# A change to a kernel

A Trainium2 kernel in raw Bass. Each change is traced through the code before it is run; then its result is given, and at the end why.

## The inputs

From the reference program:

~~~python
D_MODEL = 1024
BATCH = 1
SEQ = 256
DEPTH = 2
HEAD_DIM = 64
DIL_GROUPS = ((128, 1), (512, 4), (2048, 16))
HEADS_PER_DIL_GROUP = 4
N_HEADS_A = HEADS_PER_DIL_GROUP * len(DIL_GROUPS)
N_HEADS_B = 6
N_HEADS_C = 6
N_HEADS = N_HEADS_A + N_HEADS_B + N_HEADS_C
MIX_WIDTH = N_HEADS * HEAD_DIM
WIDTH_A = HEADS_PER_DIL_GROUP * HEAD_DIM
WIDTH_B = N_HEADS_B * HEAD_DIM
WIDTH_C = N_HEADS_C * HEAD_DIM
ROPE_DIM = HEAD_DIM // 4
ROPE_THETA = 500000.0
MOBA_BLOCK = 256
MOBA_TOPK = 3
MOBA_QCHUNK = 32
SB_QBLOCK = 128
D_FF = 4 * D_MODEL
N_BRANCHES = 3
NORM_EPS = 1e-6
IN_COLS = 3 * MIX_WIDTH + N_BRANCHES * D_MODEL
GRID_W = 64
CTX_LEN = 256
MIX_WIDTH_2 = D_MODEL
GROUP_WIDTH = MIX_WIDTH_2 // 2
N_Q_HEADS = GROUP_WIDTH // HEAD_DIM
N_KV_HEADS = N_Q_HEADS // 4
KV_WIDTH = N_KV_HEADS * HEAD_DIM
HYENA_WIDTH = GROUP_WIDTH
HYENA_ORDER = 2
HYENA_SHORT_CONV = 3
HYENA_EMB = 33
HYENA_HIDDEN = 64
HYENA_DECAY_TARGET = 1e-2
HYENA_SHORT_DECAY_PCT = 0.3
Q_BLOCK = 128
def setup_inputs(seed=0):
    out = dict(first_inputs(seed))
    for name, value in second_inputs(seed + 1).items():
        if name != "x":
            out[name + "_2"] = value
    return out
def setup_inputs(seed=0):
    import zlib
    import numpy as np
    out = dict(_drawn_inputs(seed))
    spreads = {}
    factors = {'glob_q_norm_2': 8.0,
     'glob_k_norm_2': 8.0,
     'hy_conv_b_2': 2.932,
     'win_q_norm_2': 8.0,
     'win_k_norm_2': 8.0,
     'win_sink_2': 8.0,
     'nat_q_norm_2': 8.0,
     'nat_k_norm_2': 8.0,
     'nat_rpb_2': 36.111}
    for name, (base, spread) in spreads.items():
        noise = np.random.default_rng([zlib.crc32(name.encode()), seed]).standard_normal(out[name].shape)
        drawn = base * np.exp(spread * noise) if base else spread * noise
        out[name] = jnp.asarray(drawn.astype(out[name].dtype))
    for name, factor in factors.items():
        out[name] = (out[name] * factor).astype(out[name].dtype)
    return out
~~~

## The kernel

This version passes the check below. Parts that the changes do not touch are left out, as marked.

~~~python
import math
from contextlib import ExitStack
import numpy as np
import concourse.bass as bass
from concourse import mybir
F32 = mybir.dt.float32
F32R = mybir.dt.float32r
ACT = mybir.ActivationFunctionType
ALU = mybir.AluOpType
AX_X = mybir.AxisListType.X
P = 128
SEQ = 256
D = 1024
KD = D // P
TILES = SEQ // P
DH = 64
SCALE = DH ** -0.5
EPS = 1e-6
NEG = -1e30
LAYERS = 2
# ... lines 21 to 27 left out
FF = 4096
CTX = 256
T4 = (SEQ + CTX) // P
N4 = T4 * P
QH = 8
# ... lines 33 to 38 left out
NA_ROWS, NA_COLS, GRID_W = 8, 16, 64
ROWS = SEQ // GRID_W
# ... lines 41 to 46 left out
HALF, QUARTER = 2048, 1024
SLOTS = 4
SPLITS = 4
BANKS = 8
ANY_BANK = tuple(range(BANKS))
ATTENTION_BANKS = (0, 1, 2, 3, 4)
GATE_BANKS = (5, 6, 7)
MASKS = 4
# ... lines 55 to 65 stand in the diff
    c = {"ident": np.eye(P, dtype=f)}
    c["tri"] = (i[:, None] >= i[None, :]).astype(f)
# ... lines 68 to 116 left out
def units_of_block1():
    soft = [("A", s, t) for s in range(N_A) for t in range(TILES)]
    soft += [("B", b, t) for b in range(N_B) for t in range(TILES)]
    return soft + [("C", c, 0) for c in range(N_C)]
def units_of_block2(layer):
    if layer == 0:
# ... lines 123 to 136 stand in the diff
class Signal:
    def __init__(self, sem, keys):
        self.sem = sem
        self.value = {k: n + 1 for n, k in enumerate(keys)}
        self.count = 0
    def at(self, *key):
        return self.sem, self.value[key]
    def by(self, *key):
        self.count += 1
        assert self.value[key] == self.count, (self.sem, key)
        return self.sem, self.count
class Steps:
    def __init__(self, eng, sem):
        self.eng, self.sem, self.n, self.last = eng, sem, 0, None
# ... lines 151 to 158 left out
def two_blocks(nc, A, C, out):
    ctx = ExitStack()
    with ctx:
        def sb(name, shape):
            return ctx.enter_context(nc.sbuf_tensor(name, shape, F32))
        def sem(name):
            return ctx.enter_context(nc.semaphore(name))
        raw = sb("raw", [P, SLOTS, HALF])
        w_high = ctx.enter_context(nc.sbuf_tensor("w_high", [P, SPLITS, QUARTER], F32R))
        w_low = ctx.enter_context(nc.sbuf_tensor("w_low", [P, SPLITS, QUARTER], F32R))
        X = sb("X", [P, T4, D])
        ident = sb("ident", [P, P])
        ones = sb("ones", [P, P])
        rope_a = sb("rope_a", [P, TILES, ROPE])
        g_cols = sb("g_cols", [P, 3, LAYERS, KD])
        stat = sb("stat", [P, 4, 4, 8])
        nstat = sb("nstat", [P, 4, 64])
        small = sb("small", [P, 64])
        rope_b = sb("rope_b", [P, TILES, DH])
        eps_col = sb("eps_col", [P, 2])
# ... lines 179 to 192 stand in the diff
        acts_r = nc.alloc_sbuf_tensor_at("acts_r", [P, acts_cols], F32R, offset=arena_at + 4 * scores_cols)
        hidden_r = nc.alloc_sbuf_tensor_at("hidden_r", [P, 2 * FF // P * SEQ], F32R,
                                           offset=arena_at + 4 * (scores_cols + acts_cols))
        rel_rows = nc.dram_tensor("rel_rows", (GRID_W, QH * REL_R, GRID_W), F32, kind="Internal").ap()
        def carve(at, *shape, of=arena, start=0):
            n = int(np.prod(shape))
            assert at[0] + n <= arena_cols, (at[0] + n)
            v = of[:, at[0] - start:at[0] - start + n]
            at[0] += n
            if len(shape) == 2:
                v = v.rearrange("p (a b) -> p a b", a=shape[0])
            elif len(shape) == 3:
                v = v.rearrange("p (a b c) -> p a b c", a=shape[0], b=shape[1])
            elif len(shape) == 4:
                v = v.rearrange("p (a b c d) -> p a b c d", a=shape[0], b=shape[1], c=shape[2])
            return v
        at = [0]
# ... lines 210 to 215 stand in the diff
        oT = carve(at, 2, KD, SEQ, of=acts_r, start=base)
        qkv_at = at[0]
# ... lines 218 to 220 left out
        at = [qkv_at + 2 * FF // P * SEQ]
# ... lines 222 to 226 left out
        gates = carve([qkv_at], TILES, 3, D)
        uT = carve([qkv_at], 2, FF // P, SEQ, of=hidden_r, start=qkv_at)
        xn1 = carve([qT_at], TILES, D)
        rope_tmp = carve([qT_at + 4 * D], 4, TILES, ROT, ROPE // 2)
        merged = carve([qT_at + 2 * D], TILES, D)
        gated = carve([qT_at + 4 * D], 2, 512)
# ... lines 233 to 241 stand in the diff
        hT2 = carve(at, 2, KD, N4, of=acts_r, start=base)
        q_at = at[0]
# ... lines 244 to 259 left out
        at = [base]
        Z = carve(at, T4, HY)
# ... lines 262 to 266 left out
        at = [q_at]
# ... lines 268 to 287 left out
        at = [base + 8 * D]
# ... lines 289 to 319 left out
        half_loaded = [sem(f"half_loaded{s}") for s in range(SLOTS)]
# ... lines 321 to 325 left out
        context_loaded = sem("context_loaded")
        first_loaded = sem("first_loaded")
        rope_loaded = sem("rope_loaded")
# ... lines 329 to 335 stand in the diff
        tables_loaded = sem("tables_loaded")
        w3_loaded = sem("w3_loaded")
# ... lines 338 to 355 left out
        qk_roped = Signal(sem("qk_roped"), [(l, j) for l in range(LAYERS) for j in range(2)])
# ... lines 357 to 359 left out
        merged_ready = Signal(sem("merged_ready"), [(l, c) for l in range(LAYERS) for c in range(2)])
# ... lines 361 to 363 left out
        cond_ready_s = Signal(cond_ready, [("sum",), ("done",)])
        ada_ready = Signal(sem("ada_ready"), [(l,) for l in range(LAYERS)])
# ... lines 366 to 375 left out
        probs_ready = Signal(sem("probs_ready"), [k for k in softs if kinds[k] != "G"])
# ... lines 377 to 379 left out
        cond_exp = Signal(sem("cond_exp"), [(0,)])
# ... lines 381 to 383 left out
        silu_exp = Signal(sem("silu_exp"), [(l, c) for l in range(LAYERS) for c in range(8)])
        gates_of = [(l, n) for l in range(LAYERS) for n in range(6 * TILES)]
        gate_logged = Signal(sem("gate_logged"), gates_of)
        gates_ready = Signal(sem("gates_ready"), gates_of)
        gate_exponent = Signal(sem("gate_exponent"), gates_of)
        up_ready = Signal(sem("up_ready"), [(l, m) for l in range(LAYERS) for m in range(16)])
# ... lines 390 to 394 left out
        HALVES = half_list()
        half_at = {k: n for n, k in enumerate(HALVES)}
# ... lines 397 to 400 left out
        half_used = {}
# ... lines 402 to 405 left out
        def bank(*key):
            return banks[number[key][0]]
        def filled(*key):
            b, n = number[key]
            return bank_filled[b], n + 1
        def emptied(*key):
            b, n = number[key]
            return bank_emptied[b], n + 1
        def x_group(name, l, t, c):
# ... lines 415 to 426 stand in the diff
            key = quarters[n]
            h, q = half_at[key[:4]], key[4]
            width = 512 if key[0] == "in2" and key[2] == 1 else QUARTER
            return raw[:, h % SLOTS, q * width:(q + 1) * width], w_high[:, n % SPLITS, 0:width], w_low[:, n % SPLITS, 0:width]
        class Splits:
            def __init__(self, one):
                self.one, self.n = one, 0
            def due(self, *key, ahead=0):
                p = position[key] + ahead
                while self.n < len(quarters) and (self.n < SPLITS or position[self.n - SPLITS] <= p):
                    self.one(self.n)
                    self.n += 1
        block = ctx.enter_context(nc.Block())
        @block.tensor
        def _(pe):
            mm, tr = nc.tensor.matmul, nc.tensor.transpose
            counts = {"used": 0, "order": 0}
            def open_bank(*key, among=ANY_BANK):
                b = min(among, key=lambda x: opened[x])
                number[key] = (b, uses[b])
                if uses[b]:
                    pe.wait_ge(bank_emptied[b], uses[b])
                uses[b] += 1
                opened[b] = max(opened) + 1
                return banks[b]
            def close_bank(ins, *key):
                ins.then_inc(filled(*key)[0], 1)
                counts["order"] += 1
                position[key] = counts["order"]
# ... lines 456 to 487 left out
            def tokens_by_features(slab, name, acts, tiles, width=512, among=ANY_BANK, ready=None):
                group = (name,) + slab[1:]
                o = {}
                for k in range(KD):
# ... lines 492 to 496 left out
                    for t in tiles:
# ... lines 498 to 504 left out
                        if k % 2 and t == tiles[-1]:
                            end_quarter(key, ins, *(group + (t,) if k == KD - 1 else ()))
                        yield
            def run(steps):
                for _ in steps:
                    pass
            def advance(steps, n):
# ... lines 512 to 546 stand in the diff
                        key = turned.pop(0)
                        j, b = key[2], key[3]
                        pe.wait_ge(*qk_roped.at(l, j))
                        o = open_bank(*key)
# ... lines 551 to 593 left out
                def second(u):
                    kind, h, t = U[u]
                    if kind == "C":
                        pe.wait_ge(*stick_summed.at(l, u))
                        sp = PT[:, u % 2, 384:768]
# ... lines 599 to 633 left out
                U = units_of_block1()
                filler = gate_groups()
                for u in range(len(U) + 2):
                    ended_in[(l, "at")] = []
                    if u < len(U):
                        scores(u)
# ... lines 640 to 647 stand in the diff
                for u in range(len(U)):
                    pe.wait_ge(*emptied("o", l, u))
                for b in range(4):
                    o = open_bank("oT", l, b)
                    for m in range(4):
# ... lines 653 to 659 stand in the diff
                    for b in range(2 * c, 2 * c + 2):
                        o = open_bank("mT", l, b)
                        for m in range(4):
                            k, t = 2 * b + m // 2, m % 2
                            ins = tr(o[:, m * P:(m + 1) * P], merged[:, t, k * P:(k + 1) * P], ident[:, :])
                        close_bank(ins, "mT", l, b)
# ... lines 666 to 672 stand in the diff
                        br = [k in ks for ks in kinds_k].index(True)
                        if c == 0:
# ... lines 675 to 680 left out
                        for t in range(TILES):
                            group = ("y", l, c, t, br)
                            first, end = k == kinds_k[br][0], k == kinds_k[br][-1]
                            if first:
                                open_bank(*group)
                            ins = product(bank(*group)[:, :], tiles_of(oT)(k, t), (wh[:, k % 2, :], wl[:, k % 2, :]), first, end)
                            if end:
                                close_bank(ins, *group)
                        if k % 2:
# ... lines 690 to 698 stand in the diff
                        key = ("up", l, m // 2, m % 2, j)
                        wh, wl = (w.rearrange("p (k n) -> p k n", k=KD) for w in split(*key))
                        for k in range(KD):
# ... lines 702 to 709 left out
                for k in range(FF // P):
                    key = ("down", l, k // 4, k // 2 % 2, k % 2)
                    wh, wl = split(*key)
                    if k % 2 == 0:
                        pe.wait_ge(*up_ready.at(l, k // 2))
# ... lines 715 to 802 left out
            def turn_outputs(l):
                for u in range(len(units_of_block2(l))):
                    pe.wait_ge(*emptied("o", 2 + l, u))
                for b in range(4):
                    o = open_bank("oT", 2 + l, b)
                    for m in range(4):
                        if l == 0:
                            src = o2_tok[:, m, b * P:(b + 1) * P]
                        else:
                            k = 2 * (b % 2) + m // 2
                            src = (o3_tok, y3_tok)[b // 2][:, m % 2, k * P:(k + 1) * P]
                        ins = tr(o[:, m * P:(m + 1) * P], src, ident[:, :])
                    close_bank(ins, "oT", 2 + l, b)
            def out2(l, tiles, first, second, ready=None):
# ... lines 817 to 826 stand in the diff
                    yield from feature_groups(0, j, N4)
# ... lines 828 to 944 left out
        def _(act):
            run = Steps(act, scalar_step)
            A_ = nc.scalar.activation
# ... lines 948 to 967 left out
            def round_weights(n):
                src, high, _ = raw_quarter(n)
                act.wait_ge(*half_is_loaded(half_at[quarters[n][:4]]))
# ... lines 971 to 973 left out
            splits = Splits(round_weights)
# ... lines 975 to 983 left out
            def norm_evacuate(n, which, l):
                for b in range(4):
                    splits.due("hT", n, b)
                    act.wait_ge(*filled("hT", n, b))
                    for kk in range(2):
                        k = 2 * b + kk
                        ins = A_(hT[:, 0, k, :], bank("hT", n, b)[:, kk * SEQ:(kk + 1) * SEQ], ACT.Copy,
                                 scale=g_cols[:, which, l, k:k + 1])
# ... lines 992 to 1002 left out
            for l in range(LAYERS):
# ... lines 1004 to 1008 left out
                for c in range(9):
# ... lines 1010 to 1013 left out
                    for t in range(TILES):
# ... lines 1015 to 1021 stand in the diff
                    if u >= 2:
                        act.wait_ge(*filled("o", l, u - 2))
                    if kind == "C":
                        act.wait_ge(*emptied("p", l, u, 0))
                        run(A_(PT[:, u % 2, 0:384], S[:, u % 2, 384:768], ACT.Exp, scale=SCALE), stick_weights.by(l, u))
# ... lines 1027 to 1042 left out
                copied, logs, done, ready = [], [], [], 0
                def copy_gate(key):
                    _, _, c, t = key
# ... lines 1046 to 1113 left out
                for m in range(16):
                    splits.due("up", l, m)
                    if m >= 2:
                        act.wait_ge(*up_ready.at(l, m - 2))
                    act.wait_ge(*filled("up", l, m))
# ... lines 1119 to 1124 left out
            def modulated_evacuate(n, l):
                for k in range(KD):
# ... lines 1127 to 1130 left out
                    for s in range(2):
                        cols = slice(s * SEQ, (s + 1) * SEQ)
                        ins = A_(hT2[:, 0, k, cols], bank("hT", n, k)[:, cols], ACT.Identity,
                                 scale=gain[:, k, s:s + 1], bias=ada_t[:, l, k, s:s + 1])
# ... lines 1135 to 1156 left out
            def attention2(l):
                U = units_of_block2(l)
                for u in range(len(U) + 2):
# ... lines 1160 to 1164 left out
                    if u < len(U):
# ... lines 1166 to 1168 left out
                        if kind == "G":
# ... lines 1170 to 1172 left out
                            run(A_(S[:, u % 2, 0:n], bank("s", 2, u)[:, 0:n], ACT.Exp, bias=stat[:, u % 4, 1, 0:1],
                                   scale=SCALE, accum_out=stat[:, u % 4, 2, 0:1]), emptied("s", 2, u))
# ... lines 1175 to 1178 left out
                    if u >= 2:
                        kind, h, t = U[u - 2]
                        dst = {"G": o2_tok, "W": o3_tok, "N": y3_tok}[kind]
# ... lines 1182 to 1187 left out
            act.wait_ge(context_loaded, 16)
# ... lines 1189 to 1218 left out
            for c in range(8):
                if c % 2:
                    dst = (Z, G1)[c // 4][:, :, c % 4 * P:(c % 4 + 1) * P]
# ... lines 1222 to 1266 left out
        def _(dve):
# ... lines 1268 to 1289 left out
            def subtract_high(n):
                src, high, low = raw_quarter(n)
                dve.wait_ge(high_ready, n + 1)
                run(V.tensor_tensor(low, src, high.bitcast(F32), ALU.subtract), (split_ready, n + 1))
            splits = Splits(subtract_high)
# ... lines 1295 to 1297 left out
            def norm_evacuate(n, which, l):
                for b in range(4):
                    splits.due("hT", n, b)
                    dve.wait_ge(*high_done["hT", n, b])
                    for kk in range(2):
                        k = 2 * b + kk
# ... lines 1304 to 1337 stand in the diff
                            splits.due("qkv", l, c, t)
                            dve.wait_ge(*emptied("qkv", l, c, t))
                    if l + j == 0:
                        dve.wait_ge(rope_loaded, 16)
                        dve.wait_ge(rel_stored, 16)
                    h3 = ROPE // 2
                    for t in range(TILES):
# ... lines 1345 to 1355 left out
                        run(V.tensor_tensor(x2, r[2], r[3], ALU.add), qk_roped.by(l, j) if t else None)
                    run.settle()
                for n in range(0, 12, 2):
                    j, b = n // 6, n % 6
                    splits.due("qT", l, j, b)
# ... lines 1361 to 1373 stand in the diff
                    if U[u][0] != "C":
                        st = stat[:, u % 4, :, :]
# ... lines 1376 to 1387 left out
                for u in range(len(U) + 1):
# ... lines 1389 to 1421 left out
                            emptied("p", l, u - 1, 0))
                    splits.due("s", l, min(u, len(U) - 1))
# ... lines 1424 to 1431 stand in the diff
                            dve.wait_ge(*emptied("s", l, u))
                            if u >= 2:
                                dve.wait_ge(*filled("o", l, u - 2))
                            run(V.tensor_scalar(sp, S[:, u % 2, 0:384], 0.0, None, ALU.max))
                            run.settle()
                            dve.wait_ge(*softplus_part.at(l, u))
                            run(V.scalar_tensor_tensor(out=sp, in0=S[:, u % 2, 384:768], scalar=1.0 / SCALE, in1=sp,
                                                       op0=ALU.mult, op1=ALU.add), stick_summed.by(l, u))
                gate_exponents(6 * TILES)
                for b in range(4):
                    splits.due("oT", l, b)
                    dve.wait_ge(*filled("oT", l, 3))
                    dve.wait_ge(*high_done["oT", l, b])
# ... lines 1445 to 1451 stand in the diff
                        dve.wait_ge(*high_done["mT", l, b])
                        k = slice(2 * b, 2 * b + 2)
                        run(V.tensor_tensor(hT[:, 1, k, :], bank("mT", l, b)[:, :].rearrange("p (a n) -> p a n", a=2),
                                            hT[:, 0, k, :].bitcast(F32), ALU.subtract), emptied("mT", l, b))
                dve.wait_ge(*gates_ready.at(l, 6 * TILES - 1))
                run.settle()
                for c in range(2):
                    cols = slice(c * 512, (c + 1) * 512)
                    for br in range(3):
                        for t in range(TILES):
# ... lines 1462 to 1464 left out
                            dst = merged[:, t, cols] if br == 0 else gated[:, t, :]
# ... lines 1466 to 1473 left out
                def add_to_x(name, n):
                    for t in range(TILES):
                        for c in range(2):
                            key = x_group(name, l, t, c)
                            splits.due(*key)
                            dve.wait_ge(*filled(*key))
                            x = X[:, t, c * 512:(c + 1) * 512]
                            run(V.tensor_tensor(x, x, bank(*key)[:, :], ALU.add), emptied(*key))
                    run.settle()
# ... lines 1483 to 1496 stand in the diff
                    dve.wait_ge(*high_done["up", l, m])
                    run(V.tensor_tensor(v, t, t, ALU.mult))
                    run.settle()
                    k = slice(2 * m, 2 * m + 2)
                    run(V.tensor_tensor(uT[:, 1, k, :], v.rearrange("p (a n) -> p a n", a=2), uT[:, 0, k, :].bitcast(F32),
                                        ALU.subtract), up_ready.by(l, m))
# ... lines 1503 to 1508 left out
            def modulation(l):
                run.settle()
                b = ada_bias[:, l, :].unsqueeze(2).to_broadcast([P, ADA, 2])
                run(V.tensor_tensor(ada_t[:, l], ada_t[:, l], b, ALU.add))
                run.settle()
                run(V.tensor_scalar(gain[:, :, :], ada_t[:, l, KD:2 * KD, :], 1.0, None, ALU.add))
                run.settle()
                g = g_cols[:, 2, l, :].unsqueeze(2).to_broadcast([P, KD, 2])
                run(V.tensor_tensor(gain[:, :, :], gain[:, :, :], g, ALU.mult), ada_ready.by(l))
# ... lines 1518 to 1581 left out
            def silu_finish(l, key):
                c = key[2] - HY_CH
                n, dst = (N4, (ag, hg)) if l == 0 else (SEQ, (wgT, ngT))
# ... lines 1585 to 1648 left out
            def add_gated(l, n, tiles, gate_b):
                for c in range(2):
                    for t in tiles:
# ... lines 1652 to 1657 left out
                        run.settle()
                        run(V.tensor_tensor(X[:, t, cols], X[:, t, cols], w, ALU.add),
# ... lines 1660 to 1670 stand in the diff
            for key in ended_in[(2, "before")]:
                take_features(0, key)
# ... lines 1673 to 1741 left out
            for c in range(0, 8, 2):
                dst = (Z, G1)[c // 4][:, :, c % 4 * P:(c % 4 + 1) * P]
# ... lines 1744 to 1807 left out
            for n, (key, x, gate) in enumerate((("o3", oT3, wgT), ("y3", yT3, ngT))):
# ... lines 1809 to 1813 left out
                run(V.tensor_copy(small[:, 5:6], small[:, 4:5]), out_gated.by(key))
# ... lines 1815 to 1817 left out
            add_gated(1, 6, [0, 1], gate_b1)
        @block.gpsimd
# ... lines 1820 to 1825 stand in the diff
            pool.dma_start(rel_pad[0:n, GRID_W - NA_COLS:GRID_W - NA_COLS + REL_C],
                           A["nat_rpb_2"][0].rearrange("h r c -> (h r) c")).then_inc(rel_loaded, 16)
            pool.wait_ge(rel_loaded, 16)
            run(G.tensor_scalar(rel_pad[0:n, :], rel_pad[0:n, :], 1.0 / SCALE, None, ALU.mult))
# ... lines 1830 to 1843 left out
            for n, name in enumerate(("glob_q", "glob_k", "win_q", "win_k", "nat_q", "nat_k")):
                loads.append((head_gain[:, n, :], A[name + "_norm_2"][0].partition_broadcast(P)))
            for n in range(3):
                loads.append((conv_w[:, n, :], A["hy_conv_w_2"][0, n].rearrange("(c p) -> p c", p=P)))
            loads.append((conv_w[:, 3, :], A["hy_conv_b_2"][0].rearrange("(c p) -> p c", p=P)))
            for n, name in enumerate(("hy_b1_2", "hy_b2_2", "hy_freq_2")):
                loads.append((hid[:, n:n + 1], A[name].rearrange("a n -> n a")))
# ... lines 1851 to 1887 stand in the diff
            for u in range(len(units_of_block2(0))):
                pool.wait_ge(*filled("o", 2, u))
            for dst, src in ((decay.rearrange("p t n -> p (t n)"), C["decay"]),
                             (fourier_inv.rearrange("p a b n -> p (a b n)"), C["fourier"][:, 4 * SEQ:8 * SEQ])):
                pool.dma_start(dst, src).then_inc(tables_loaded, 16)
            pool.wait_ge(*out_gated.at("o2"))
            pool.dma_start(w3[0:HID, :, :, :].rearrange("k o d n -> k (o d n)"), A["hy_w3_2"][0]).then_inc(w3_loaded, 16)
            pool.wait_ge(*silu_used.at(0))
            pool.dma_start(skip_b.rearrange("p o n -> p (o n)"),
                           A["hy_skip_2"][0].rearrange("o n -> (o n)").partition_broadcast(P)).then_inc(skip_loaded, 16)
            pool.wait_ge(*filled("hT", 6, 7))
            for r in range(ROWS):
                part = slice(r % 2 * GRID_W, (r % 2 + 1) * GRID_W)
                src = rel_rows.rearrange("c (h r) k -> c h r k", h=QH)[:, :, NA_ROWS - 1 - r:NA_ROWS - 1 - r + ROWS, :]
                pool.dma_start(rel_bias[part, r // 2, :, :], src.rearrange("c h r k -> c h (r k)")).then_inc(bias_loaded, 16)
# ... lines 1903 to 1911 left out
        def _(sp):
            x_rows = A["x"][0].rearrange("(t p) n -> p t n", p=P)
            sp.dma_start(X[:, 0:TILES, :], x_rows).then_inc(x_loaded, 16)
            sp.dma_start(ident[:, :], C["ident"]).then_inc(first_loaded, 16)
# ... lines 1916 to 1919 left out
            with nc.allow_non_contiguous_dma("small vectors, once"):
                sp.dma_start(*first_gain).then_inc(first_loaded, 16)
            rows = lambda w: w.rearrange("(k p) n -> p k n", p=P)
            for n, key in enumerate(HALVES):
                name, l, c, h = key
                s = n % SLOTS
                if key == ("in", 0, 2, 0):
                    sp.dma_start(rope_a[:, :, :].rearrange("p t n -> p (t n)"), C["rope_a"]).then_inc(rope_loaded, 16)
# ... lines 1928 to 1933 stand in the diff
                        sp.wait_ge(*half_used[m])
                    else:
                        sp.wait_ge(split_ready, quarter_at[HALVES[m] + (1,)] + 1)
                cols = slice(c * 512, (c + 1) * 512)
                dst = raw[:, s, :].rearrange("p (k n) -> p k n", k=4)
                if name == "out":
                    parts = ((("w_out_a", 0, 2, 0), ("w_out_b", 0, 2, 2)), (("w_out_b", 2, 3, 0), ("w_out_c", 0, 3, 1)))[h]
                    for w, k0, k1, at_k in parts:
                        sp.dma_start(dst[:, at_k:at_k + k1 - k0, :], rows(A[w][l, k0 * P:k1 * P, cols])).then_inc(half_loaded[s], 16)
                    continue
                if name == "down":
                    dst, src = raw[:, s, :].rearrange("p (k n) -> p k n", k=2), rows(A["w_down"][l, (2 * c + h) * 2 * P:(2 * c + h + 1) * 2 * P, :])
                    sp.dma_start(dst, src).then_inc(half_loaded[s], 16)
# ... lines 1947 to 1954 left out
                else:
                    dst = raw[:, s, 0:4 * (b - a)].rearrange("p (k n) -> p k n", k=4)
                    sp.dma_start(dst, rows(w[4 * h * P:4 * (h + 1) * P, a:b])).then_inc(half_loaded[s], 16)
            sp.wait_ge(*x_added.at(6))
            sp.dma_start(out.rearrange("(t p) n -> p t n", p=P), X[:, 0:TILES, :]).then_inc(out_stored, 16)
            sp.wait_ge(out_stored, 16)
# ... lines 1961 to 1965 left out
def kernel(**inputs):
# ... lines 1967 to 1969 left out
    arrays, A, C = {}, {}, {}
    for name in INPUTS:
        arrays["in_" + name] = np.ascontiguousarray(inputs[name])
        A[name] = nc.dram_tensor("in_" + name, arrays["in_" + name].shape, F32, kind="ExternalInput").ap()
    for name, a in constants().items():
        arrays["const_" + name] = a
        C[name] = nc.dram_tensor("const_" + name, a.shape, F32, kind="ExternalInput").ap()
# ... lines 1977 to 1980 left out
~~~

## The check

Each version is built for the chip and then run in the instruction-level simulator with its race detector on. The run must end, and the outputs must be finite and agree with the reference within bounds. A version can fail by a data race, a semaphore race, a deadlock, NaN or inf, wrong values, a read of memory that it has not written, or a refusal by the build. The simulator fills memory that was never written with NaN and refuses most reads of bytes that still belong to an earlier tile. The race detector takes semaphore waits and drains, with what follows from them, as order. Queue order serves between TensorE's matmuls and transposes, except in the row-tile case below; on another engine it does not order a compute instruction's write after an earlier compute instruction's read, whatever the distance. It also counts as data races, when nothing orders them, two engines on one PSUM bank and 32-partition quadrant, reads included; two matmuls from different row tiles of one tiling mode into one bank and quadrant; and two Pool instructions in which different Q7 cores both read or both write the same 16 partitions, the cores being counted from each operand's start partition. A wait on an engine's compute instruction covers its earlier compute instructions. Most reads of SBUF or PSUM bytes last written under another tensor's name are refused, padding included.

## Change 1, to the kernel above

~~~diff
--- before.py
+++ after.py
@@ -55,11 +55,7 @@
 LATE = 2 + 5 + 2 + 6 + 4 + 3
 BIASES = ROWS + 2
 ADA = 3 * KD
-ADA_PARTS = LAYERS * 24
-def ada_places():
-    return [n % 2 for n in range(35)] + [2 + n % 2 for n in range(5)] + [3, 2, 4, 5, 6, 3, 2, 4]
-def ada_in_attention(l, u):
-    return u % 2 == 1 and (l == 0 or 9 <= u <= 23)
+ADA_GROUPS = LAYERS * 6
 def constants():
     f = np.float32
     i = np.arange(P)
@@ -123,14 +119,17 @@
         return [("G", h, t) for h in range(QH) for t in range(T4)]
     return [(k, h, t) for k in ("W", "N") for h in range(QH) for t in range(TILES)]
 def half_list():
+    ada = iter([("ada", l, c) for l in range(LAYERS) for c in range(6)])
     slabs = []
     for l in range(LAYERS):
-        slabs += [("in", l, c) for c in range(15)]
-        slabs += [("out", l, c) for c in range(2)] + [("o", l, c) for c in range(2)]
-        slabs += [("up", l, c) for c in range(8)] + [("down", l, c) for c in range(8)]
-    for l in range(LAYERS):
-        slabs += [("in2", l, c) for c in range(7)]
-        slabs += [("out2", l, c) for c in range(2)]
+        slabs += [("in", l, 0)] + ([next(ada), ("in", l, 1), next(ada)] if l else [("in", l, 1)])
+        slabs += [("in", l, c) for c in range(2, 15)]
+        slabs += [("out", l, 0), next(ada), ("out", l, 1), ("o", l, 0), next(ada), ("o", l, 1)]
+        slabs += [("up", l, 0), next(ada), ("up", l, 1), next(ada)] + [("up", l, c) for c in range(2, 8)]
+        slabs += [("down", l, c) for c in range(8)]
+    slabs += [("in2", 0, 0), next(ada), ("in2", 0, 1), next(ada)] + [("in2", 0, c) for c in range(2, 7)]
+    slabs += [("out2", 0, c) for c in range(2)]
+    slabs += [("in2", 1, c) for c in range(7)] + [("out2", 1, c) for c in range(2)]
     return [s + (h,) for s in slabs for h in range(2)]
 def by_features(key):
     return key[0] == "up" or (key[0] == "in2" and key[2] >= (2 if key[1] == 0 else 5))
@@ -179,14 +178,14 @@
         ada_t = sb("ada_t", [P, LAYERS, ADA, 2])
         ada_bias = sb("ada_bias", [P, LAYERS, ADA])
         gain = sb("gain", [P, KD, 2])
-        cond = sb("cond", [P, KD, 2])
+        cond = sb("cond", [P, KD, 32])
         cond_e = sb("cond_e", [P, KD, 2])
         sink = sb("sink", [P, QH])
         sink_neg = sb("sink_neg", [P, QH])
         head_gain = sb("head_gain", [P, 6, DH])
         conv_w = sb("conv_w", [P, 4, HY_CH])
         hid = sb("hid", [HID, 8])
-        arena_cols = 31000
+        arena_cols = 30720
         arena_at = (nc.sbuf_base + 31) // 32 * 32
         arena = sb("arena", [P, arena_cols])
         scores_cols, acts_cols = 4 * 768, 4 * KD * SEQ
@@ -210,6 +209,7 @@
         S = carve(at, 2, 768)
         PT = carve(at, 2, 768)
         work = arena[:, 0:2048]
+        ada_rows = arena[:, 2560:3072]
         base = at[0]
         hT = carve(at, 2, KD, SEQ, of=acts_r, start=base)
         o_tok = carve([at[0] + KD * SEQ], TILES, D)
@@ -233,9 +233,6 @@
         final_g = carve([base + 4 * D], D)
         assert qT_at + 2 * MIX // P * SEQ <= qkv_at + 2 * FF // P * SEQ
         gate_log = carve(at, 2, 512)
-        ada_raw = [X[:, 2, :], X[:, 3, :]]
-        ada_raw += [carve([27 * D], D), carve([28 * D], D)] + [carve([n * D], D) for n in range(3)]
-        assert qkv_at + 2 * FF // P * SEQ == 27 * D
         rel_pad = carve([at[0] - 2 * GRID_W], 2 * GRID_W)
         rel_toep = carve([qT_at + 2 * D], GRID_W, GRID_W)
         at = [base]
@@ -329,7 +326,7 @@
         masks_loaded = sem("masks_loaded")
         late_loaded = sem("late_loaded")
         fourier_loaded = sem("fourier_loaded")
-        ada_loaded = [sem(f"ada_loaded{p}") for p in range(7)]
+        cond_zeroed = sem("cond_zeroed")
         cond_loaded = sem("cond_loaded")
         final_g_loaded = sem("final_g_loaded")
         hidden_loaded = sem("hidden_loaded")
@@ -415,12 +412,6 @@
             return (name, l, c, t) if name == "wo" else (name, l, t, c)
         def half_is_loaded(n):
             return half_loaded[n % SLOTS], 16 * sum(loads_of[m] for m in range(n % SLOTS, n + 1, SLOTS))
-        def ada_is_loaded(n):
-            places = ada_places()
-            return ada_loaded[places[n]], 16 * places[:n + 1].count(places[n])
-        def ada_before(n):
-            places = ada_places()
-            return max((m for m in range(n) if places[m] == places[n]), default=None)
         def probs_at(l, u):
             return emptied("s", l, u) if kinds[l, u] == "G" else probs_ready.at(l, u)
         def raw_quarter(n):
@@ -512,35 +503,47 @@
                 for _ in range(n):
                     if next(steps, "end") == "end":
                         return
-            ada_next = [0]
-            def ada_parts(count, among=ANY_BANK):
-                for _ in range(count):
-                    n = ada_next[0]
-                    ada_next[0] += 1
-                    if n == 0:
-                        pe.wait_ge(*cond_ready_s.at("done"))
-                    pe.wait_ge(*ada_is_loaded(n))
-                    w = ada_raw[ada_places()[n]].rearrange("p (k n) -> p k n", k=2)
-                    o = open_bank("ada", n, among=among)
-                    for f in range(4):
-                        for kk in range(2):
-                            ins = mm(o[:, 2 * f:2 * f + 2], w[:, kk, f * P:(f + 1) * P], cond[:, n % 4 * 2 + kk, :],
-                                     start=kk == 0, stop=kk == 1)
-                    close_bank(ins, "ada", n)
+            ada_next, ada_turned = [0], [0]
+            def ada_group():
+                g = ada_next[0]
+                ada_next[0] += 1
+                if g == 0:
+                    pe.wait_ge(*cond_ready_s.at("done"))
+                o = open_bank("ada", g)
+                for h in range(2):
+                    n = half_at["ada", g // 6, g % 6, h]
+                    pe.wait_ge(*half_is_loaded(n))
+                    w = raw[:, n % SLOTS, :].rearrange("p (k n) -> p k n", k=4)
+                    for j in range(4):
+                        ins = mm(o[32 * j:32 * (j + 1), :], cond[:, 4 * h + j, :], w[:, j, :], start=h == 0, stop=h == 1)
+                    half_used[n] = filled("ada", g)
+                close_bank(ins, "ada", g)
+            def ada_turn():
+                g = ada_turned[0]
+                ada_turned[0] += 1
+                pe.wait_ge(*emptied("ada", g))
+                o = open_bank("adaT", g)
+                for f in range(4):
+                    ins = tr(o[:, f * P:(f + 1) * P], ada_rows[:, f * P:(f + 1) * P], ident[:, :])
+                close_bank(ins, "adaT", g)
             pe.wait_ge(first_loaded, 2 * 16)
             pe.wait_ge(ones_set, 1)
             for l in range(LAYERS):
                 if l:
-                    ada_parts(2)
+                    ada_turn()
+                    ada_group()
                 norm_transposes(2 * l, xn1, TILES, 2)
                 if l:
-                    ada_parts(2)
+                    ada_turn()
+                    ada_group()
                 turned = [("qT", l, 0, b) for b in range(6)] + [("qT", l, 1, b) for b in range(6)]
                 for c in range(9):
                     turned_token = (lambda k: emptied("hT", 2 * l, k // 2)) if c == 0 else None
                     steps = tokens_by_features(("in", l, c), "qkv", tiles_of(hT), range(TILES), ready=turned_token)
                     if c < 6:
                         run(steps)
+                        if l and c == 0:
+                            ada_turn()
                         continue
                     for _ in range(4):
                         advance(steps, 4)
@@ -640,8 +643,6 @@
                     if 1 <= u <= len(U):
                         second(u - 1)
                     advance(filler, 1000 if u >= len(U) else 3 if U[u][0] == "A" else 4)
-                    if u < len(U) and ada_in_attention(l, u):
-                        ada_parts(1, ATTENTION_BANKS)
                     if u >= 2:
                         values(u - 2)
                     ended_in[(l, u)] = ended_in[(l, "at")]
@@ -653,7 +654,7 @@
                         k, t = 2 * b + m // 2, m % 2
                         ins = tr(o[:, m * P:(m + 1) * P], o_tok[:, t, k * P:(k + 1) * P], ident[:, :])
                     close_bank(ins, "oT", l, b)
-                ada_parts(2)
+                ada_group()
                 kinds_k = (range(0, 2), range(2, 5), range(5, 8))
                 def turn_merged(c):
                     pe.wait_ge(*merged_ready.at(l, c))
@@ -666,7 +667,8 @@
                 def merged_turned(k):
                     if k == 4:
                         turn_merged(1)
-                        ada_parts(2)
+                        ada_turn()
+                        ada_group()
                     return emptied("mT", l, k // 2)
                 for c in range(2):
                     for k in range(KD):
@@ -690,9 +692,11 @@
                             end_quarter(key, ins, *(group if end else ()))
                 for c in range(2):
                     run(tokens_by_features(("o", l, c), "wo", tiles_of(hT), range(TILES), ready=None if c else merged_turned))
-                ada_parts(2)
+                ada_turn()
+                ada_group()
                 norm_transposes(2 * l + 1, xn1, TILES, 2)
-                ada_parts(1 if l else 2)
+                ada_turn()
+                ada_group()
                 for m in range(16):
                     o = open_bank("up", l, m)
                     for j in range(2):
@@ -817,10 +821,14 @@
                 acts = lambda k, t: tiles_of(first)(k, t) if k < 4 else tiles_of(second)(k - 4, t)
                 for c in range(2):
                     run(tokens_by_features(("out2", l, c), "out2", acts, tiles, ready=None if c else ready))
-            ada_parts(8)
-            assert ada_next[0] == ADA_PARTS
+            ada_turn()
+            ada_group()
             norm_transposes(5, xn2, T4, 1)
+            ada_turn()
+            ada_group()
             project2(0, 0, range(T4))
+            ada_turn()
+            assert ada_turned[0] == ADA_GROUPS
             project2(0, 1, range(T4))
             def fill0():
                 for j in range(2, 7):
@@ -1015,7 +1023,7 @@
                         copy_out(qkv[:, c // 3, t, c % 3 * 512:(c % 3 + 1) * 512], bank("qkv", l, c, t)[:, :], "qkv", l, c, t)
                 if l == 0:
                     act.wait_ge(cond_loaded, 2 * 16)
-                    run(A_(cond_e[:, :, :], cond[:, :, :], ACT.Exp, scale=-1.0), cond_exp.by(0))
+                    run(A_(cond_e[:, :, :], cond[:, :, 0:2], ACT.Exp, scale=-1.0), cond_exp.by(0))
                 U = units_of_block1()
                 def take_second(u):
                     kind, h, t = U[u]
@@ -1304,34 +1312,34 @@
                         run(V.scalar_tensor_tensor(out=hT[:, 1, k, :], in0=bank("hT", n, b)[:, kk * SEQ:(kk + 1) * SEQ],
                                                    scalar=g_cols[:, which, l, k:k + 1], in1=hT[:, 0, k, :].bitcast(F32),
                                                    op0=ALU.mult, op1=ALU.subtract), emptied("hT", n, b) if kk else None)
-            ada_taken = [0]
-            def take_ada(count):
-                for _ in range(count):
-                    n = ada_taken[0]
-                    ada_taken[0] += 1
-                    at = n // 4 % 6 * 4
-                    dst = ada_t[:, n // 24, at:at + 4, :]
-                    part = bank("ada", n)[:, 0:8].rearrange("p (f s) -> p f s", f=4)
-                    dve.wait_ge(*filled("ada", n))
-                    if n % 4 == 0:
-                        run(V.tensor_copy(dst, part), emptied("ada", n))
-                    else:
-                        dve.wait_ge(*emptied("ada", n - 1))
-                        run(V.tensor_tensor(dst, dst, part, ALU.add), emptied("ada", n))
+            ada_taken, ada_added = [0], [0]
+            def take_ada():
+                g = ada_taken[0]
+                ada_taken[0] += 1
+                dve.wait_ge(*filled("ada", g))
+                run(V.tensor_copy(ada_rows, bank("ada", g)[:, :]), emptied("ada", g))
+            def turn_ada():
+                g = ada_added[0]
+                ada_added[0] += 1
+                dve.wait_ge(*filled("adaT", g))
+                parts = bank("adaT", g)[:, :].rearrange("p (f j m) -> p f m j", f=4, j=4)[:, :, 0:2, :]
+                run(V.tensor_reduce(ada_t[:, g // 6, g % 6 * 4:g % 6 * 4 + 4, :], parts, AX_X, ALU.add), emptied("adaT", g))
             run(V.memset(ones[:, :], 1.0))
             run(V.memset(eps_col[:, 0:1], EPS))
             V.memset(eps_col[:, 1:2], 1.0).then_inc(ones_set, 1)
             dve.wait_ge(ones_set, 1)
             dve.wait_ge(x_loaded, 16)
             for l in range(LAYERS):
+                if l:
+                    turn_ada()
+                    take_ada()
                 norm_finish(2 * l, TILES, xn1)
-                if l:
-                    take_ada(2)
-                else:
+                if l == 0:
                     dve.wait_ge(first_loaded, 2 * 16)
                 norm_evacuate(2 * l, 0, l)
                 if l:
-                    take_ada(2)
+                    turn_ada()
+                    take_ada()
                 for j in range(2):
                     for c in range(3 * j, 3 * j + 3):
                         for t in range(TILES):
@@ -1361,13 +1369,15 @@
                     dve.wait_ge(*filled("qT", l, j, b))
                     run(V.tensor_copy(qkT[:, j, 2 * b:2 * b + 2, :], bank("qT", l, j, b)[:, :].rearrange("p (a n) -> p a n", a=2)),
                         emptied("qT", l, j, b))
-                if l == 0:
+                if l:
+                    turn_ada()
+                else:
                     dve.wait_ge(*cond_exp.at(0))
                     run(V.tensor_scalar(cond_e[:, :, :], cond_e[:, :, :], 1.0, None, ALU.add), cond_ready_s.by("sum"))
                     run.settle()
                     run(V.reciprocal(cond_e[:, :, :], cond_e[:, :, :]))
                     run.settle()
-                    run(V.tensor_tensor(cond[:, :, :], cond[:, :, :], cond_e[:, :, :], ALU.mult), cond_ready_s.by("done"))
+                    run(V.tensor_tensor(cond[:, :, 0:2], cond[:, :, 0:2], cond_e[:, :, :], ALU.mult), cond_ready_s.by("done"))
                 U = units_of_block1()
                 last_p = lambda u: filled("p", l, u, 1 if U[u][0] == "A" and U[u][2] else 0)
                 def invert_sum(u):
@@ -1424,8 +1434,6 @@
                     if u >= 1:
                         invert_sum(u - 1)
                         exponents = gate_exponents(logged_by[(l, u)])
-                    if u < len(U) and ada_in_attention(l, u):
-                        take_ada(1)
                     if u < len(U):
                         if kind == "C":
                             sp = PT[:, u % 2, 384:768]
@@ -1445,7 +1453,7 @@
                     k = slice(2 * b, 2 * b + 2)
                     run(V.tensor_tensor(oT[:, 1, k, :], bank("oT", l, b)[:, :].rearrange("p (a n) -> p a n", a=2),
                                         oT[:, 0, k, :].bitcast(F32), ALU.subtract), emptied("oT", l, b))
-                take_ada(2)
+                take_ada()
                 def take_merged(c):
                     for b in range(2 * c, 2 * c + 2):
                         splits.due("mT", l, b)
@@ -1483,14 +1491,17 @@
                     run(V.tensor_copy(small[:, 2:3], X[:, 1, D - 1:D]), x_added.by(n))
                     run.settle()
                 take_merged(1)
-                take_ada(2)
+                turn_ada()
+                take_ada()
                 add_to_x("wo", 2 * l)
                 if l == 0:
                     dve.wait_ge(late_loaded, LATE * 16)
+                turn_ada()
+                take_ada()
                 norm_finish(2 * l + 1, TILES, xn1)
-                take_ada(2)
                 norm_evacuate(2 * l + 1, 1, l)
-                take_ada(1 if l else 2)
+                turn_ada()
+                take_ada()
                 for m in range(16):
                     splits.due("up", l, m)
                     t, v = up_tmp[:, m % 2, 0, :], up_tmp[:, m % 2, 1, :]
@@ -1660,11 +1671,14 @@
                             x_added.by(n) if c and t == tiles[-1] else None)
             run(V.memset(small[:, 3:5], 0.0))
             run(V.tensor_scalar(sink_neg[:, :], sink[:, :], -1.0, None, ALU.mult))
-            take_ada(5)
+            modulation(0)
+            turn_ada()
+            take_ada()
             norm_finish(5, T4, xn2)
-            take_ada(3)
-            modulation(0)
             modulated_evacuate(5, 0, mod_tmp)
+            turn_ada()
+            take_ada()
+            turn_ada()
             modulation(1)
             heads_norm(0, 0, q2, T4, QH, 0, True, None, [("in2", 0, 0, t) for t in range(T4)], ("in2", 0, 1, T4 - 1))
             heads_norm(0, 1, kv2[:, :, 0:KVH * DH], T4, KVH, 1, True, k2d, [("in2", 0, 1, t) for t in range(T4)])
@@ -1820,6 +1834,7 @@
         def _(pool):
             run = Steps(pool, pool_step)
             G = nc.gpsimd
+            G.memset(cond[:, :, :], 0.0).then_inc(cond_zeroed, 1)
             n = QH * REL_R
             run(G.memset(rel_pad[0:n, :], 0.0))
             run.settle()
@@ -1851,37 +1866,14 @@
             assert len(loads) == LATE, len(loads)
             pool.wait_ge(*qk_roped.at(0, 1))
             with nc.allow_non_contiguous_dma("small vectors, once"):
+                pool.wait_ge(cond_zeroed, 1)
                 pool.dma_start(cond[:, :, 0], A["c_2"][0].rearrange("(k p) -> p k", p=P)).then_inc(cond_loaded, 16)
                 pool.dma_start(cond[:, :, 1], A["c_ctx_2"].rearrange("(k p) -> p k", p=P)).then_inc(cond_loaded, 16)
-            def load_ada(n):
-                l, c, k = n // 24, n // 4 % 6, n % 4 * 2
-                if ada_before(n) is not None:
-                    pool.wait_ge(*filled("ada", ada_before(n)))
-                src = A["w_ada_2"][l, k * P:(k + 2) * P, c * 512:(c + 1) * 512].rearrange("(k p) n -> p k n", p=P)
-                dst = ada_raw[ada_places()[n]].rearrange("p (k n) -> p k n", k=2)
-                pool.dma_start(dst, src).then_inc(ada_loaded[ada_places()[n]], 16)
-            load_ada(0)
-            load_ada(1)
-            with nc.allow_non_contiguous_dma("small vectors, once"):
                 for dst, src in loads:
                     pool.dma_start(dst, src).then_inc(late_loaded, 16)
-            for n in range(2, 35):
-                load_ada(n)
-            for n in (33, 34):
-                pool.wait_ge(*filled("ada", n))
-            pool.dma_start(X[:, TILES:T4, :], A["ctx_2"][0].rearrange("(t p) n -> p t n", p=P)).then_inc(context_loaded, 16)
-            pool.wait_ge(*filled("o", 1, len(units_of_block1()) - 1))
-            pool.wait_ge(*gates_ready.at(1, 6 * TILES - 1))
-            for n in range(35, 37):
-                load_ada(n)
             pool.wait_ge(*merged_ready.at(1, 1))
             pool.dma_start(final_g, A["norm_final"].partition_broadcast(P)).then_inc(final_g_loaded, 16)
             pool.dma_start(fourier_fwd.rearrange("p a b n -> p (a b n)"), C["fourier"][:, 0:4 * SEQ]).then_inc(fourier_loaded, 16)
-            for n in range(37, 42):
-                load_ada(n)
-            pool.wait_ge(*up_ready.at(1, 15))
-            for n in range(42, ADA_PARTS):
-                load_ada(n)
             pool.wait_ge(*heads_ready.at(0, 1))
             for dst, src in ((positions, C["positions"]), (hyena_w1, A["hy_w1_2"][0]), (hyena_w2, A["hy_w2_2"][0])):
                 pool.dma_start(dst, src).then_inc(hidden_loaded, 16)
@@ -1928,6 +1920,8 @@
                 if key == ("in", 0, 5, 0):
                     for dst, src in masks:
                         sp.dma_start(dst, src).then_inc(masks_loaded, 16)
+                if key == ("o", 0, 0, 0):
+                    sp.dma_start(X[:, TILES:T4, :], A["ctx_2"][0].rearrange("(t p) n -> p t n", p=P)).then_inc(context_loaded, 16)
                 if n >= SLOTS:
                     m = n - SLOTS
                     if m in half_used:
~~~

### Trace

1. Hunks in order.
- Constants: the ada placement functions go and `ADA_GROUPS` = 12 comes.
- `half_list`: ada slabs join the raw slot ring (4 slots).
- `cond` becomes [P, 8, 32]; `arena_cols` goes from 31000 to 30720.
- `ada_rows = arena[:, 2560:3072]`; `ada_raw` and `ada_loaded` go; `cond_zeroed` comes.
- PE: `ada_group` (banks "ada") and `ada_turn` (banks "adaT") replace `ada_parts`, at new places.
- ACT: Exp reads `cond[:, :, 0:2]`.
- DVE: `take_ada` and `turn_ada`, at new places; `modulation(0)` moves earlier.
- Pool: memset of `cond`; the ada loads go.
- SP: the context load into X[:, 2:4] moves here, before ("o", 0, 0, 0).

2. Space. `cond` grows by 8*30*4 = 960 bytes per partition; the arena shrinks by 280*4 = 1120. The net is 160 bytes less. The removed assertion gave `qkv_at + 2*FF//P*SEQ` = 27648, and 30720 leaves 3072 columns above it. The lines between that point and `gate_log` are left out, so the carve bound there cannot be added up fully; nothing printed exceeds it.

3. Are the new matmuls legal? `mm(o[32*j:32*(j+1), :], cond[:, 4*h+j, :], w[:, j, :], start=h == 0, ...)` has K = 128, M = 32, N = 512. Each output starts at 0/32/64/96 and fills one 2 KiB bank. The Trainium skill's PSUM page says `first_mm` clears bits over the bank times the written quadrants, so the four groups in different quadrants are independent. They are column tiles over all rows, not different row tiles. All 128 partitions get written (columns 2 to 31 of `cond` are zero), so `take_ada` reads no stale bytes. Closed.

4. Who writes `cond` first? Pool's memset increments `cond_zeroed`; Pool waits for 1 before the two DMAs; ACT waits `cond_loaded` 32; DVE signals "done" after `cond_exp`; PE waits `cond_ready_s.at("done")`. The chain orders zeros, loads and product before the matmul. Closed.

5. Does the reduce give the right sums? The transpose puts row 32j+m of block f at column f*128+32j+m. `"p (f j m) -> p f m j"` with m in 0:2 sums over the four j, each j already holding h = 0 and 1. That covers all eight k. The output [P, 4, 2] matches. Closed.

6. `ada_rows` overlaps PT[:, 1, 256:768]. In layer 0 the write by `take_ada` follows `dve.wait_ge(*filled("oT", l, 3))`, a PE instruction after all value matmuls. The write for group g+1 follows `filled("ada", g+1)`, and PE issues that after transpose g, so the earlier read has ended. No fault in the printed lines.

7. Raw slots. Can group 3 starve? Number the halves from out0 = 0,1: g0 2,3; out1 4,5; o0 6,7; g1 8,9; o1 10,11; up0 12,13; g2 14,15; up1 16,17; g3 18,19. Load 16 needs half 12 split, while PE runs group 3 before "up". The split of up0 is due at the latest at `splits.due("hT", n, b)` in `norm_evacuate`, which DVE runs before `turn_ada(); take_ada()`. Its four quarters only need the four o1 quarters ended. No cycle. Groups 4 and 5 go the same way with in(1,0). The loader's branch for "ada" and the definition of `quarters` are left out, so nothing is claimed of them.

8. Context load: X[:, 2:4] no longer holds weights, the layer loops touch tiles 0 and 1 only, and ACT waits `context_loaded` 16. Closed.

9. Pairing of PE and DVE, layer by layer. Layer 0: PE group0; turn0, group1; turn1, group2; norm; turn2, group3. DVE: take0; turn0, take1; add; turn1, take2; norm; turn2, take3. These match. Layer 1 start: PE turn3, group4, norm_transposes, turn4, group5; DVE turn3, take4, norm, turn4, take5. These match too. Then PE runs, inside the loop over c:
`run(steps)` / `if l and c == 0: ada_turn()`
so turn 5 comes after qkv slab 0. DVE runs the matching `turn_ada()` only at `if l: turn_ada()`, after the loop that copies every second qT bank. Does an adaT bank held that long block PE?

10. The bank rule is `b = min(among, key=lambda x: opened[x])`, then `pe.wait_ge(bank_emptied[b], uses[b])`, then `opened[b] = max(opened) + 1`. It takes the least recently opened bank, whether or not it has been emptied. The qkv calls pass no `among`, so all 8 banks serve. Each (c, t) takes a whole bank: `bank("qkv", l, c, t)[:, :]` is copied into 512 columns.

11. Run it from adaT 5, in bank B. The following opens are c=1 t0, t1 (1, 2); c=2 t0, t1 (3, 4); c=3 t0, t1 (5, 6); c=4 t0 (7); c=4 t1 (8). The first seven take the seven other banks, all opened earlier than B. The eighth must take B, so PE waits for `bank_emptied[B]` to include the emptying of adaT 5. For c below 6 nothing else is opened between these: the qT transposes belong to the later branch with `advance(steps, 4)`.

12. What increments it? Only `run(V.tensor_reduce(...), emptied("adaT", g))` in `turn_ada`, with g = 5. DVE reaches it after `for j in range(2): for c in range(3*j, 3*j+3): for t in range(TILES)` with `dve.wait_ge(*emptied("qkv", l, c, t))`. At j = 1 that waits for qkv (1,4,1) and (1,5,t). ACT empties those after PE has filled them, and PE is stopped before the first matmul of (1,4,1). Even past that, DVE would need `filled("qT", l, j, b)`, which PE issues at c of 6 and above. So PE waits for DVE's reduce and DVE waits for PE's qkv slab.

13. Could another engine or an earlier DVE call free B? Count the calls: before the j loop in layer 1, DVE has made exactly turns 3 and 4, with `ada_added` then at 5. The next call is the one after the qT loop. No ACT or Pool line empties "adaT". The cycle stands whatever the physical index of B and on every schedule.

14. The remaining end: groups 10 and 11 pair with turn9, take10, norm, evacuate, turn10, take11, turn11 on DVE. There PE opens four in2 banks before turn11, and DVE calls `turn_ada` before `heads_norm`, so that place closes. `modulation(0)` follows turn 5, and its late vectors were waited for in layer 0.

15. Weighing: the numeric content, zeroing and column tiles hold in the printed lines. The fault met first, and certain, is the wait cycle at layer 1: the eighth bank opened after adaT 5 is its own bank, and its release sits behind qkv slabs not yet produced. The forecast is a hang at qkv slab 4 of layer 1.

Verdict before the run: it deadlocks (chance of passing: 6 in 100).

### Result

The version deadlocked.

~~~text
DeadlockException: Deadlock detected!
simulate(): machine quiescent with 44 timeline(s) still parked — deadlock:
  core 0 I-10135: parked on SemWait { wait: SyncWait { sync_type: semaphore, id: 122, ant_name: Some("quarter_used"), wait_mode: sem_ge_imm, wait_value: Some(115), wait_reg: None }, receive_overhead_ns: 8 }
  core 0 I-12973: parked on SemWait { wait: SyncWait { sync_type: semaphore, id: 120, ant_name: Some("high_ready"), wait_mode: sem_ge_imm, wait_value: Some(161), wait_reg: None }, receive_overhead_ns: 7 }
  core 0 I-15387: parked on SemWait { wait: SyncWait { sync_type: semaphore, id: 152, ant_name: Some("merged_ready"), wait_mode: sem_ge_imm, wait_value: Some(4), wait_reg: None }, receive_overhead_ns: 8 }
  core 0 I-15675: parked on SemWait { wait: SyncWait { sync_type: semaphore, id: 121, ant_name: Some("split_ready"), wait_mode: sem_ge_imm, wait_value: Some(162), wait_reg: None }, receive_overhead_ns: 0 }
  core 0 I-3258: parked on SemWait { wait: SyncWait { sync_type: semaphore, id: 114, ant_name: Some("bank_emptied6"), wait_mode: sem_ge_imm, wait_value: Some(17), wait_reg: None }, receive_overhead_ns: 29 }
[cut]
~~~

## Trying a fix

Steps 9 to 13 found this fault. The wait for `bank_emptied6` to reach 17 fits the tensor queue's eighth open after adaT 5; `high_ready` 161 and `split_ready` 162 likely belong to quarters of slab `("in", 1, 5)`, behind it. The list is cut. `turn_ada()` must precede those slabs.

~~~diff
--- before.py
+++ after.py
@@ -1346,4 +1346,6 @@
                             splits.due("qkv", l, c, t)
                             dve.wait_ge(*emptied("qkv", l, c, t))
+                        if l and c == 0:
+                            turn_ada()
                     if l + j == 0:
                         dve.wait_ge(rope_loaded, 16)
@@ -1370,7 +1372,5 @@
                     run(V.tensor_copy(qkT[:, j, 2 * b:2 * b + 2, :], bank("qT", l, j, b)[:, :].rearrange("p (a n) -> p a n", a=2)),
                         emptied("qT", l, j, b))
-                if l:
-                    turn_ada()
-                else:
+                if l == 0:
                     dve.wait_ge(*cond_exp.at(0))
                     run(V.tensor_scalar(cond_e[:, :, :], cond_e[:, :, :], 1.0, None, ALU.add), cond_ready_s.by("sum"))
~~~

The vector queue now reduces adaT 5 after slab 0, where the tensor queue transposes it, so its bank is free long before slab 4 reopens it. The transpose needs only `take_ada` of group 5, which already stands earlier, and the number of turns stays twelve. Groups 6 to 9 repeat a pattern that layer 0 completed. The risk lies in the unrun end, groups 10 and 11 among the in2 slabs, and in left-out users of `ada_rows`. Chance of passing: 80 in 100.

The patched version passed the check.

The pass confirms that adaT 5's late release closed the cycle, and it covers the unrun end with groups 10 and 11; the patched version was not run on a chip. The patch cures the fault and keeps the whole change. The vector queue now waits for `filled("adaT", 5)` before `splits.due("qkv", 1, 1, 0)`. "Needs only `take_ada`" is too narrow: the transpose also follows `run(steps)` for slab 0.

## Why change 1 failed

The rule comes from the code's `open_bank`: it takes the least recently opened bank, emptied or not, and waits, so a release must not stand behind work that PE issues after reopening that bank. Before the change, PE issued `ada_parts(2)` twice ahead of layer 1's qkv slabs and DVE took all four parts with two `take_ada(2)` calls ahead of its qkv loop, so no ada bank stayed held across them. A chip would hang too, since semaphore waits form the cycle.

The trace in hindsight. Steps 10 to 13 decided it, and they hold. Step 12 places DVE at the `emptied` waits; by the message it likely parks just before, in `splits.due("qkv", 1, 4, 0)`, which is part of the same cycle. The failing run did not reach step 14's closing of turn 11; the patched version runs through it with those lines unchanged and passes. Steps 2 and 7 left the carve bound and the loader's "ada" branch to left-out lines, and the pass shows no fault there.

To carry over. When a PSUM result is inserted into a PE stream that rotates through all banks, count the opens until its bank returns, and check that the consumer's release comes before any wait on work behind that reuse.
